# A change to a kernel

A Trainium2 kernel in Tile. Each change is traced through the code before it is run; then its result is given, and at the end why.

## The inputs

From the reference program:

~~~python
D_MODEL = 1024
BATCH = 1
SEQ = 1024
DEPTH = 2
N_HEADS = 8
N_KV_HEADS = 2
HEAD_DIM = 64
ATTN_WIDTH = N_HEADS * HEAD_DIM
KV_WIDTH = N_KV_HEADS * HEAD_DIM
WINDOW = 128
ROT_DIM = HEAD_DIM // 4
ROPE_THETA = 500000.0
HGRN_HEADS = 4
HGRN_HEAD_DIM = 128
HGRN_WIDTH = HGRN_HEADS * HGRN_HEAD_DIM
CHUNK = 64
NORM_EPS = 1e-6
MASK_VALUE = -1e30
SPLITS = (ATTN_WIDTH, KV_WIDTH, KV_WIDTH, ATTN_WIDTH,
          HGRN_WIDTH, HGRN_WIDTH, HGRN_WIDTH, HGRN_WIDTH,
          D_MODEL, D_MODEL)
IN_WIDTH = 2 * ATTN_WIDTH + 2 * KV_WIDTH + 4 * HGRN_WIDTH + 2 * D_MODEL
kernel_name = 'hybrid_swa_sink_hgrn2_gated_merge'
_drawn_inputs = setup_inputs
def setup_inputs(seed: int = 0) -> dict:
    key = jax.random.key(seed)
    ks = jax.random.split(key, 12)
    f32 = jnp.float32
    x = jax.random.normal(ks[0], (BATCH, SEQ, D_MODEL), f32)
    offsets = jax.random.randint(ks[1], (BATCH, 1), 0, 1024, dtype=jnp.int32)
    positions = (jnp.arange(SEQ, dtype=jnp.int32)[None, :] + offsets).astype(jnp.int32)
    norm_w = 1.0 + 0.02 * jax.random.normal(ks[2], (DEPTH, D_MODEL), f32)
    w_in = jax.random.normal(ks[3], (DEPTH, D_MODEL, IN_WIDTH), f32) * D_MODEL ** -0.5
    attn_sinks = 0.5 * jax.random.normal(ks[4], (DEPTH, N_HEADS), f32)
    hgrn_norm_w = 1.0 + 0.02 * jax.random.normal(ks[5], (DEPTH, HGRN_HEAD_DIM), f32)
    w_up_attn = jax.random.normal(ks[6], (DEPTH, ATTN_WIDTH, D_MODEL), f32) * ATTN_WIDTH ** -0.5
    w_up_hgrn = jax.random.normal(ks[7], (DEPTH, HGRN_WIDTH, D_MODEL), f32) * HGRN_WIDTH ** -0.5
    w_out = jax.random.normal(ks[8], (DEPTH, D_MODEL, D_MODEL), f32) * D_MODEL ** -0.5
    lb_logits = 0.1 * jax.random.normal(ks[9], (DEPTH, HGRN_WIDTH), f32)
    final_norm_w = 1.0 + 0.02 * jax.random.normal(ks[10], (D_MODEL,), f32)
    return {'x': x, 'positions': positions, 'norm_w': norm_w, 'w_in': w_in,
            'attn_sinks': attn_sinks, 'hgrn_norm_w': hgrn_norm_w, 'w_up_attn': w_up_attn,
            'w_up_hgrn': w_up_hgrn, 'w_out': w_out, 'lb_logits': lb_logits,
            'final_norm_w': final_norm_w}
def setup_inputs(seed=0):
    import zlib
    import numpy as np
    out = dict(_drawn_inputs(seed))
    spreads = {}
    factors = {'norm_w': 4.126,
     'attn_sinks': 27.08,
     'hgrn_norm_w': 6.191,
     'lb_logits': 8.0,
     'final_norm_w': 8.545}
    for name, (base, spread) in spreads.items():
        noise = np.random.default_rng([zlib.crc32(name.encode()), seed]).standard_normal(out[name].shape)
        drawn = base * np.exp(spread * noise) if base else spread * noise
        out[name] = __import__('jax').numpy.asarray(drawn.astype(out[name].dtype))
    for name, factor in factors.items():
        out[name] = (out[name] * factor).astype(out[name].dtype)
    return out
~~~

## The kernel

This version passes the check below.

~~~python
import math
from contextlib import ExitStack
import numpy as np
import concourse.bass as bass
import concourse.tile as tile
from concourse import mybir
from concourse._compat import with_exitstack
F32 = mybir.dt.float32
F32R = mybir.dt.float32r
I32 = mybir.dt.int32
AF = mybir.ActivationFunctionType
ALU = mybir.AluOpType
AX = mybir.AxisListType
P = 128
T = 1024
D = 1024
DEPTH = 2
NB = T // P
KT = D // P
NH = 8
HD = 64
NHG = 4
EPS = 1e-6
THETA = 500000.0
HALF = 8
IN_W = 5376
OQ, OKV, OZ, OQH, OF, OI, OG, OGA, OGH = 0, 512, 768, 1280, 1792, 2304, 2816, 3328, 4352
NLOW = 5
NSLOT = 38
@with_exitstack
def trunk_kernel(ctx, tc, x, positions, norm_w, w_in, attn_sinks, hgrn_norm_w, w_up_attn,
                 w_up_hgrn, w_out, lb_logits, final_norm_w, c_ident, c_side, c_upper, c_diag, c_lev,
                 c_freq, out):
    nc = tc.nc
    V, S, G, PE = nc.vector, nc.scalar, nc.gpsimd, nc.tensor
    cp = ctx.enter_context(tc.tile_pool(name="cp", bufs=1))
    wp = ctx.enter_context(tc.tile_pool(name="wp", bufs=2))
    sp = ctx.enter_context(tc.tile_pool(name="sp", bufs=NSLOT))
    ap_ = ctx.enter_context(tc.tile_pool(name="ap", bufs=2))
    st = ctx.enter_context(tc.tile_pool(name="st", bufs=3))
    dp = ctx.enter_context(tc.tile_pool(name="dp", bufs=1, space=bass.MemoryType.DRAM))
    pj = ctx.enter_context(tc.tile_pool(name="pj", bufs=3, space=bass.MemoryType.PSUM))
    ps = ctx.enter_context(tc.tile_pool(name="ps", bufs=5, space=bass.MemoryType.PSUM))
    def slot(shape, name, dt=F32):
        return sp.tile(shape, dt, tag="slot", name=name)
    def bank(shape, name):
        return ps.tile(shape, F32, tag="bank", name=name)
    def bcast_row(row, nm):
        t = slot([P, D], nm)
        nc.sync.dma_start(t, row.rearrange("(o d) -> o d", o=1).broadcast_to([P, D]))
        return t
    junk = cp.tile([P, D], F32, name="junk")
    def load_x(b, L):
        xn = slot([P, D], f"x_{L}_{b}")
        nc.sync.dma_start(xn, (x[0] if L == 0 else xd)[b * P:(b + 1) * P])
        return xn
    def load_chunk(w, c0, nm, k=KT, wide=False):
        raw = slot([P, k, P], f"wr_{nm}") if wide else wp.tile([P, k, P], F32, tag="wraw", name=f"wr_{nm}")
        nc.sync.dma_start(raw, w[:, c0:c0 + P].rearrange("(k p) c -> p k c", p=P))
        return raw
    xns = [load_x(b, 0) for b in range(2)]
    wb = bcast_row(norm_w[0], "nw_0")
    ident = cp.tile([P, P], F32, name="ident")
    nc.sync.dma_start(ident, c_ident)
    qkv = [(OQ + j * P, HD ** -0.5) for j in range(4)]
    qkv = [(OKV, 1.0)] + qkv[:2] + [(OKV + P, 1.0)] + qkv[2:]
    raws = [load_chunk(w_in[0], qkv[j][0], f"a0_{j}", wide=j > 1) for j in range(4)]
    xns += [load_x(b, 0) for b in range(2, NB)]
    xd = dp.tile([T, D], F32, name="xd")
    def rsqrt(ssum, n, scale, nm):
        ms = st.tile([P, NB], F32, tag="ms", name=f"ms_{nm}")[:, :n]
        V.tensor_scalar(out=ms, in0=ssum, scalar1=scale, scalar2=EPS, op0=ALU.mult, op1=ALU.add)
        yi = st.tile([P, NB], I32, tag="yi", name=f"yi_{nm}")[:, :n]
        V.tensor_scalar(out=yi, in0=ms.bitcast(I32), scalar1=1, scalar2=None, op0=ALU.logical_shift_right)
        y = st.tile([P, NB], F32, tag="y", name=f"y_{nm}")[:, :n]
        V.tensor_scalar(out=y.bitcast(I32), in0=yi, scalar1=-1.0, scalar2=float(0x5F3759DF),
                        op0=ALU.mult, op1=ALU.add)
        t = st.tile([P, NB], F32, tag="yt", name=f"yt_{nm}")[:, :n]
        for _ in range(3):
            V.tensor_tensor(out=t, in0=y, in1=y, op=ALU.mult)
            V.scalar_tensor_tensor(out=t, in0=t, scalar=-0.5, in1=ms, op0=ALU.mult, op1=ALU.mult)
            V.scalar_tensor_tensor(out=y, in0=t, scalar=1.5, in1=y, op0=ALU.add, op1=ALU.mult)
        return y
    def split_w(raw, nm, shape):
        hi = wp.tile(shape, F32R, tag="whi", name=f"whi_{nm}")
        lo = wp.tile(shape, F32R, tag="wlo", name=f"wlo_{nm}")
        S.copy(hi, raw)
        V.tensor_tensor(out=lo, in0=raw, in1=hi.bitcast(F32), op=ALU.subtract)
        return hi, lo
    def chunk(w, c0, nm, k=KT):
        return split_w(load_chunk(w, c0, nm, k), nm, [P, k, P])
    def proj3(acc, terms):
        n = len(terms)
        for i, (lh, ll, rh, rl) in enumerate(terms):
            PE.matmul(acc, lhsT=ll, rhs=rh, start=i == 0, stop=False)
            PE.matmul(acc, lhsT=lh, rhs=rl, start=False, stop=False)
            PE.matmul(acc, lhsT=lh, rhs=rh, start=False, stop=i == n - 1)
    class HT:
        def __init__(self, nm):
            self.hi = [[slot([P, 2, 512], f"hh_{nm}_{a}_{j}", F32R) for j in range(KT // 2)] for a in range(2)]
            self.lo = [[slot([P, 2, 512], f"hl_{nm}_{a}_{j}", F32R) for j in range(KT // 2)] for a in range(2)]
        def half(self, a, k):
            return self.hi[a][k // 2][:, k % 2], self.lo[a][k // 2][:, k % 2]
        def block(self, b, k):
            a, o = b // 4, (b % 4) * P
            h, l = self.half(a, k)
            return h[:, o:o + P], l[:, o:o + P]
    def norm_scale(xs, wb, nm, pin=False):
        keep = tc.keep_in_program_order if pin else lambda ins: ins
        n = len(xs)
        ss = st.tile([P, NB], F32, tag="ss", name=f"ss_{nm}")[:, :n]
        for j in range(n):
            keep(S.activation(junk, xs[j], AF.Square, accum_out=ss[:, j:j + 1]))
        r = rsqrt(ss, n, 1.0 / D, nm)
        for j in range(n):
            keep(V.scalar_tensor_tensor(out=xs[j], in0=xs[j], scalar=r[:, j:j + 1], in1=wb, op0=ALU.mult,
                                        op1=ALU.mult))
            yield xs[j]
    def norm_blocks(xs, wb, hT, b0, nm):
        norm_turn(norm_scale(xs, wb, nm), hT, b0, nm)
    def norm_turn(ys, hT, b0, nm):
        for b, y in enumerate(ys, b0):
            a, o = b // 4, (b % 4) * P
            for g in range(2):
                tp = bank([P, 4, P], f"tp_{nm}_{b}_{g}")
                for j in range(4):
                    k = 4 * g + j
                    PE.transpose(tp[:, j], y[:, k * P:(k + 1) * P], ident)
                for j in range(2):
                    kp = 2 * g + j
                    hi = hT.hi[a][kp][:, :, o:o + P]
                    S.copy(hi, tp[:, 2 * j:2 * j + 2])
                    V.tensor_tensor(out=hT.lo[a][kp][:, :, o:o + P], in0=tp[:, 2 * j:2 * j + 2],
                                    in1=hi.bitcast(F32), op=ALU.subtract)
    def colsA(wh, wl, hT, nm, use, groups):
        for a, o, n in groups:
            acc = pj.tile([P, n], F32, tag="pj", name=f"pj_{nm}_{a}_{o}")
            terms = []
            for k in range(KT):
                h, l = hT.half(a, k)
                terms.append((wh[:, k], wl[:, k], h[:, o:o + n], l[:, o:o + n]))
            proj3(acc, terms)
            use(a, slice(o, o + n), slice(a * 512 + o, a * 512 + o + n), acc)
    H0, H1 = (0, 0, 512), (1, 0, 512)
    def projA(w, c0, hT, nm, use):
        wh, wl = chunk(w, c0, nm)
        colsA(wh, wl, hT, nm, use, [H0, H1])
    def split_slot(raw, nm, shape):
        hi = slot(shape, f"wh_{nm}", F32R)
        lo = slot(shape, f"wl_{nm}", F32R)
        S.copy(hi, raw)
        V.tensor_tensor(out=lo, in0=raw, in1=hi.bitcast(F32), op=ALU.subtract)
        return hi, lo
    def split_rows(w, c0, n, nm, first=0):
        g = 1024 // n
        res = {}
        for k in range(0, KT, g):
            raw = wp.tile([P, g, n], F32, tag="wraw", name=f"wr_{nm}_{k}")
            nc.sync.dma_start(raw, w[k * P:(k + g) * P, c0:c0 + n].rearrange("(k p) c -> p k c", p=P))
            hi, lo = (split_w if k < first else split_slot)(raw, f"{nm}_{k}", [P, g, n])
            for j in range(g):
                res[k + j] = (hi[:, j], lo[:, j])
        return res
    hT = HT("0")
    for L in range(DEPTH):
        wi = w_in[L]
        tr = []
        def a_chunk(j, w, groups):
            if len(tr) == j:
                tr.append(slot([P, T], f"tr_{L}_{j}"))
            def use(a, o, t, acc):
                S.activation(tr[j][:, t], acc, AF.Copy, scale=qkv[j][1])
            colsA(w[0], w[1], hT, f"a{L}_{j}", use, groups)
        if L == 0:
            hT = HT("0")
            norm_blocks(xns[0:2], wb, hT, 0, "n0_0")
            aw = [split_w(raws[j], f"a0_{j}", [P, KT, P]) for j in range(2)]
            aw += [split_slot(raws[j], f"a0_{j}", [P, KT, P]) for j in range(2, 4)]
            ys = list(norm_scale(xns[2:4], wb, "n0_2", True))
            for j in range(4):
                a_chunk(j, aw[j], [(0, 0, 256)])
            norm_turn(ys, hT, 2, "n0_2")
            ys = list(norm_scale(xns[4:6], wb, "n0_4", True))
            for j in range(4):
                a_chunk(j, aw[j], [(0, 256, 256)])
            norm_turn(ys, hT, 4, "n0_4")
            norm_blocks(xns[6:8], wb, hT, 6, "n0_6")
            for j in range(4):
                a_chunk(j, aw[j], [H1])
            done = 4
            side = cp.tile([P, 2, P], F32, name="side")
            nc.sync.dma_start(side, c_side)
            upper = cp.tile([P, P], I32, name="upper")
            nc.sync.dma_start(upper, c_upper)
            never = cp.tile([P, 1], F32, name="never")
            G.memset(never, -1e30)
            mdiag = cp.tile([P, 32], F32, name="mdiag")
            nc.sync.dma_start(mdiag, c_diag)
            mlev = cp.tile([P, NLOW, 32], I32, name="mlev")
            nc.sync.dma_start(mlev, c_lev)
            freq = cp.tile([P, HALF], F32, name="freq")
            nc.sync.dma_start(freq, c_freq)
            posi = cp.tile([P, NB], I32, name="posi")
            nc.sync.dma_start(posi, positions.rearrange("o (b p) -> p (o b)", p=P))
            sink = cp.tile([P, DEPTH, NH], F32, name="sink")
            nc.sync.dma_start(sink, attn_sinks.rearrange("(o l) h -> o l h", o=1).broadcast_to([P, DEPTH, NH]))
            hnw = cp.tile([P, DEPTH], F32, name="hnw")
            nc.sync.dma_start(hnw, hgrn_norm_w.rearrange("l p -> p l"))
            lbl = cp.tile([P, DEPTH, NHG], F32, name="lbl")
            nc.sync.dma_start(lbl, lb_logits.rearrange("l (h p) -> p l h", p=P))
            lbm = cp.tile([P, NHG], F32, name="lbm")
            tc.keep_in_program_order(V.tensor_tensor(out=lbm, in0=lbl[:, 0], in1=lbl[:, 1], op=ALU.max))
            lbe = cp.tile([P, DEPTH, NHG], F32, name="lbe")
            for l in range(DEPTH):
                V.tensor_tensor(out=lbe[:, l], in0=lbl[:, l], in1=lbm, op=ALU.subtract)
            S.activation(lbe, lbe, AF.Exp)
            lbs = cp.tile([P, NHG], F32, name="lbs")
            V.tensor_tensor(out=lbs, in0=lbe[:, 0], in1=lbe[:, 1], op=ALU.add)
            V.reciprocal(lbs, lbs)
            lsm = cp.tile([P, DEPTH, NHG], F32, name="lsm")
            for l in range(DEPTH):
                V.tensor_tensor(out=lsm[:, l], in0=lbe[:, l], in1=lbs, op=ALU.mult)
            lb = cp.tile([P, DEPTH, NHG], F32, name="lb")
            V.tensor_tensor(out=lb[:, 0], in0=lsm[:, 0], in1=lsm[:, 0], op=ALU.subtract)
            lbc = cp.tile([P, NHG], F32, name="lbc")
            V.tensor_tensor(out=lbc, in0=lsm[:, 0], in1=lsm[:, 1], op=ALU.add)
            V.tensor_tensor(out=lb[:, 1], in0=lbc, in1=lsm[:, 0], op=ALU.subtract)
            oml = cp.tile([P, DEPTH, NHG], F32, name="oml")
            V.tensor_scalar(out=oml, in0=lb, scalar1=-1.0, scalar2=1.0, op0=ALU.mult, op1=ALU.add)
            posf = cp.tile([P, NB], F32, name="posf")
            tc.keep_in_program_order(V.tensor_copy(posf, posi))
            ang = cp.tile([P, NB, HALF], F32, name="ang")
            for b in range(NB):
                V.tensor_scalar(out=ang[:, b], in0=freq, scalar1=posf[:, b:b + 1], scalar2=None, op0=ALU.mult)
            nrn = cp.tile([P, NB, HALF], F32, name="nrn")
            big = 1.5 * 2.0 ** 23
            V.tensor_scalar(out=nrn, in0=ang, scalar1=1.0 / (2.0 * math.pi), scalar2=None, op0=ALU.mult)
            V.tensor_scalar(out=nrn, in0=nrn, scalar1=big, scalar2=None, op0=ALU.add)
            V.tensor_scalar(out=nrn, in0=nrn, scalar1=-big, scalar2=None, op0=ALU.add)
            rest = 2.0 * math.pi
            for bits in (2, 8, 8, 24):
                if bits == 24:
                    c = float(np.float32(rest))
                else:
                    e = math.floor(math.log2(rest))
                    q = 2.0 ** (e - (7 if bits == 8 else 7))
                    c = math.floor(rest / q) * q
                V.scalar_tensor_tensor(out=ang, in0=nrn, scalar=-c, in1=ang, op0=ALU.mult, op1=ALU.add)
                rest -= c
            V.tensor_scalar(out=ang, in0=ang, scalar1=3.1415925, scalar2=-3.1415925, op0=ALU.min, op1=ALU.max)
            cosn = slot([P, NB, P], "cosn")
            G.memset(cosn, 1.0)
            sinn = slot([P, NB, P], "sinn")
            G.memset(sinn, 0.0)
            S.activation(sinn[:, :, HALF:2 * HALF], ang, AF.Sin)
            S.activation(nrn, ang, AF.Sin, scale=0.5)
            V.tensor_scalar(out=sinn[:, :, 0:HALF], in0=sinn[:, :, HALF:2 * HALF], scalar1=-1.0, scalar2=None,
                            op0=ALU.mult)
            V.tensor_copy(sinn[:, :, HD:HD + 2 * HALF], sinn[:, :, 0:2 * HALF])
            V.tensor_tensor(out=nrn, in0=nrn, in1=nrn, op=ALU.mult)
            for j in (0, HALF, HD, HD + HALF):
                V.tensor_scalar(out=cosn[:, :, j:j + HALF], in0=nrn, scalar1=-2.0, scalar2=1.0, op0=ALU.mult,
                                op1=ALU.add)
            cosT = cp.tile([P, T], F32, name="cosT")
            sinT = cp.tile([P, T], F32, name="sinT")
            for src, dst in ((cosn, cosT), (sinn, sinT)):
                for g in range(2):
                    tp = bank([P, 4, P], f"tt_{g}")
                    for j in range(4):
                        PE.transpose(tp[:, j], src[:, 4 * g + j], ident)
                    S.copy(dst[:, g * 512:(g + 1) * 512], tp.rearrange("p j t -> p (j t)"))
            other = [cp.tile([P, T], F32, name=f"other_{j}") for j in range(2)]
            for j in range(2):
                G.memset(other[j], 0.0)
            scT = cp.tile([P, NB, P], F32, name="scT")
            G.memset(scT, 0.0)
        else:
            aw = [chunk(wi, qkv[j][0], f"a{L}_{j}") for j in range(2)]
            for j in range(2):
                a_chunk(j, aw[j], [H0])
            norm_blocks(xnl, wb, hT, 4, f"n{L}_1")
            for j in range(2):
                a_chunk(j, aw[j], [H1])
            done = 2
        LO, HI = slice(0, HD), slice(HD, P)
        qs, ks = [], []
        others, vn = {}, slot([P, NB, P], f"vn_{L}")
        def partner(j):
            if j != 3:
                others[j] = other[(j - j // 3) % 2]
                for r in range(2):
                    for i in range(2):
                        o = r * HD + i * HALF
                        e = r * HD + (1 - i) * HALF
                        nc.sync.dma_start(others[j][o:o + HALF], tr[j][e:e + HALF])
                return
            for g in range(2):
                tp = bank([P, 4, P], f"tv_{L}_{g}")
                for i in range(4):
                    PE.transpose(tp[:, i], tr[3][:, (4 * g + i) * P:(4 * g + i + 1) * P], ident)
                S.copy(vn[:, 4 * g:4 * g + 4], tp)
        def stack(j):
            y, o = slot([P, T], f"y_{L}_{j}"), others[j]
            G.tensor_tensor(out=y, in0=tr[j], in1=cosT, op=ALU.mult)
            V.tensor_tensor(out=o, in0=o, in1=sinT, op=ALU.mult)
            V.tensor_tensor(out=y, in0=y, in1=o, op=ALU.add)
            if j == 0:
                for g, (own, far) in enumerate(((LO, HI), (HI, LO))):
                    ks.append([slot([P, T], f"ks_{L}_{g}_{r}", F32R) for r in range(2)])
                    hi, lo = ks[g][1 - g], ks[g][g]
                    S.copy(hi[own], y[own])
                    V.tensor_tensor(out=lo[own], in0=y[own], in1=hi[own].bitcast(F32), op=ALU.subtract)
                    nc.sync.dma_start(lo[far].bitcast(F32), hi[own].bitcast(F32))
                    nc.sync.dma_start(hi[far].bitcast(F32), lo[own].bitcast(F32))
            else:
                qs.append([slot([P, T], f"qs_{L}_{j}_{r}", F32R) for r in range(2)])
                ql = slot([P, T], f"ql_{L}_{j}", F32R)
                for q, own, far in ((qs[-1][0], LO, HI), (qs[-1][1], HI, LO)):
                    S.copy(q[own], y[own])
                    V.tensor_tensor(out=ql[own], in0=y[own], in1=q[own].bitcast(F32), op=ALU.subtract)
                    nc.sync.dma_start(q[far].bitcast(F32), ql[own].bitcast(F32))
        for j in ([0, 1, 3] if L == 0 else [0, 1]):
            partner(j)
        for j in range(done, 6):
            a_chunk(j, chunk(wi, qkv[j][0], f"a{L}_{j}"), [H0, H1])
            if L == 0 and j == 4:
                stack(0)
                stack(1)
                partner(2)
            elif L == 0:
                stack(2)
            elif j == 2:
                stack(0)
            elif j == 3:
                stack(1)
            elif j == 4:
                stack(2)
            else:
                stack(4)
            partner(j)
        zs = [[slot([P, 2, 512], f"z_{L}_{a}_{j}") for j in range(2)] for a in range(2)]
        zdone, adone = set(), [0, 0]
        probs = {}
        def z(j, w, a):
            def use(a, o, t, acc):
                n = adone[a] * P
                out = zs[a][j // 2][:, j % 2]
                if n:
                    S.activation(acc[:, :n], acc[:, :n], AF.Silu)
                    V.tensor_tensor(out=out[:, :n], in0=acc[:, :n], in1=out[:, :n], op=ALU.mult)
                if n < 512:
                    S.activation(out[:, n:], acc[:, n:], AF.Silu)
                zdone.add((j, a))
            colsA(w[0], w[1], hT, f"z{L}_{j}", use, [(a, 0, 512)])
        def scores(b):
            nm = f"{L}_{b}"
            f = 0 if b else 1
            mx = st.tile([P, NH], F32, tag="mx", name=f"mx_{nm}")
            sm = st.tile([P, NH], F32, tag="sm", name=f"sm_{nm}")
            es = st.tile([P, NH], F32, tag="es", name=f"es_{nm}")
            pr = slot([P, NH, P], f"pr_{nm}")
            qc = slice(b * P, (b + 1) * P)
            kc = slice((b - 1 + f) * P, (b + 1) * P)
            for g in range(2):
                scs = [bank([P, 2, 2, P], f"sc_{nm}_{g}_{r}") for r in range(2)]
                for i in range(2):
                    for r in range(2):
                        PE.matmul(scs[r][:, i, f:].rearrange("p t k -> p (t k)"), lhsT=qs[2 * g + i][r][:, qc],
                                  rhs=ks[g][r][:, kc], start=True, stop=False)
                    for r, own in enumerate((LO, HI)):
                        PE.matmul(scs[r][:, i, f:].rearrange("p t k -> p (t k)"), lhsT=qs[2 * g + i][r][own, qc],
                                  rhs=ks[g][1 - r][own, kc], start=False, stop=True)
                for r in range(2):
                    pv = pr[:, 4 * g:4 * g + 4].rearrange("p (i r) k -> p i r k", r=2)[:, :, r]
                    S.copy(pv, scs[r][:, :, 1])
                    V.copy_predicated(pv, upper.unsqueeze(1).broadcast_to([P, 2, P]),
                                      scs[r][:, :, 0] if b else never.unsqueeze(2).broadcast_to([P, 2, P]))
                V.tensor_reduce(out=mx[:, 4 * g:4 * g + 4], in_=pr[:, 4 * g:4 * g + 4], axis=AX.X, op=ALU.max)
            V.tensor_tensor(out=mx, in0=mx, in1=sink[:, L], op=ALU.max)
            V.tensor_tensor(out=es, in0=sink[:, L], in1=mx, op=ALU.subtract)
            V.tensor_scalar(out=mx, in0=mx, scalar1=-1.0, scalar2=None, op0=ALU.mult)
            S.activation(es, es, AF.Exp)
            for h in range(NH):
                S.activation(pr[:, h], pr[:, h], AF.Exp, bias=mx[:, h:h + 1], accum_out=sm[:, h:h + 1])
            V.tensor_tensor(out=sm, in0=sm, in1=es, op=ALU.add)
            V.reciprocal(sm, sm)
            V.tensor_tensor(out=pr, in0=pr, in1=sm.unsqueeze(2).broadcast_to([P, NH, P]), op=ALU.mult)
            probs[b] = pr
        def values(b):
            nm = f"{L}_{b}"
            pr = probs.pop(b)
            av = bank([P, 4, P], f"av_{nm}")
            for g in range(2):
                tp = bank([P, 2, 2, P], f"tp_{nm}_{g}")
                for j in range(4):
                    PE.transpose(tp[:, j % 2, j // 2], pr[:, 4 * g + j], ident)
                pT = slot([P, 2, 4, P], f"pT_{nm}_{g}")
                for pt in ([0, 1] if b else [1]):
                    V.tensor_tensor(out=pT[:, pt], in0=tp.rearrange("p r i q -> p (r i) q"),
                                    in1=side[:, pt].unsqueeze(1).broadcast_to([P, 4, P]), op=ALU.mult)
                for pt in ([0, 1] if b else [1]):
                    for r in range(2):
                        PE.matmul(av[r * HD:(r + 1) * HD, 2 * g:2 * g + 2].rearrange("p h q -> p (h q)"),
                                  lhsT=vn[:, b if pt else b - 1, g * HD:(g + 1) * HD],
                                  rhs=pT[:, pt, 2 * r:2 * r + 2].rearrange("p h q -> p (h q)"),
                                  start=pt == 0 or b == 0, stop=pt == 1)
            a, o = b // 4, (b % 4) * P
            for j in range(2):
                z = zs[a][j][:, :, o:o + P]
                n = [(2 * j + i, a) in zdone for i in range(2)]
                if n[0] == n[1]:
                    n = [n[0]]
                for i, have in enumerate(n):
                    c = slice(i, i + 1 if len(n) > 1 else 2)
                    if have:
                        V.tensor_tensor(out=z[:, c], in0=av[:, 2 * j:2 * j + 2][:, c], in1=z[:, c], op=ALU.mult)
                    else:
                        S.copy(z[:, c], av[:, 2 * j:2 * j + 2][:, c])
            adone[a] += 1
        for u in range(NB):
            if u % 2 == 0:
                zw = chunk(wi, OZ + u // 2 * P, f"z{L}_{u // 2}")
            z(u // 2, zw, u % 2)
            if u == 0:
                if L == 0:
                    stack(4)
                stack(5)
            if u > 2:
                values(u - 3)
            if u:
                scores(u - 1)
        def split_act(src, nm):
            res = []
            for a in range(2):
                row = []
                for j in range(2):
                    hi = slot([P, 2, 512], f"{nm}h_{a}_{j}", F32R)
                    lo = slot([P, 2, 512], f"{nm}l_{a}_{j}", F32R)
                    S.copy(hi, src[a][j])
                    V.tensor_tensor(out=lo, in0=src[a][j], in1=hi.bitcast(F32), op=ALU.subtract)
                    row.append((hi, lo))
                res.append(row)
            return res
        bt = [[None] * 2 for _ in range(2)]
        for h in range(NHG):
            nm = f"{L}_{h}"
            if h == NHG - 1:
                asp = split_act(zs, f"a{L}")
            f1 = slot([P, T], f"f1_{nm}")
            R = slot([P, T], f"R_{nm}")
            Q = slot([P, T], f"Q_{nm}")
            gs = slot([P, T], f"gs_{nm}")
            def use_f(a, o, t, acc):
                S.activation(f1[:, t], acc, AF.Sigmoid)
                S.activation(R[:, t], acc, AF.Sigmoid, scale=-1.0)
            def use_q(a, o, t, acc):
                S.activation(Q[:, t], acc, AF.Silu)
            def use_g(a, o, t, acc):
                S.activation(gs[:, t], acc, AF.Silu)
            projA(wi, OF + h * P, hT, f"f{nm}", use_f)
            if h:
                finish_head()
            if h == 0:
                values(NB - 3)
                scores(NB - 1)
            projA(wi, OQH + h * P, hT, f"qh{nm}", use_q)
            if h == 0:
                values(NB - 2)
                values(NB - 1)
                wis = split_rows(wi, OI, 512, f"i{L}")
                it = [slot([P, NB, P], f"i_{L}_{j}") for j in range(NHG)]
                for b in range(NB):
                    acc = pj.tile([P, 512], F32, tag="pj", name=f"pi_{L}_{b}")
                    proj3(acc, [hT.block(b, k) + wis[k] for k in range(KT)])
                    for j in range(NHG):
                        if j % 2:
                            S.copy(it[j][:, b], acc[:, j * P:(j + 1) * P])
                        else:
                            V.tensor_copy(it[j][:, b], acc[:, j * P:(j + 1) * P])
            V.tensor_scalar(out=f1, in0=f1, scalar1=oml[:, L, h:h + 1], scalar2=lb[:, L, h:h + 1],
                            op0=ALU.mult, op1=ALU.add)
            V.tensor_scalar(out=R, in0=R, scalar1=oml[:, L, h:h + 1], scalar2=None, op0=ALU.mult)
            def low(lv):
                for c in range(NB):
                    for q in range(4):
                        o = c * P + q * 32
                        PE.matmul(lv[q * 32:(q + 1) * 32, c], lhsT=R[:, o:o + 32], rhs=Q[:, o:o + 32],
                                  start=True, stop=True)
            tab = slot([P, T], f"tab_{nm}")
            F = f1
            off = 0
            def grow(hh):
                nonlocal F, off
                n = T // (2 * hh)
                Fv = F[:, 0:2 * n].rearrange("p (n j) -> p n j", j=2)
                Qv = Q.rearrange("p (n j e) -> p n j e", j=2, e=hh)
                Rv = R.rearrange("p (n j e) -> p n j e", j=2, e=hh)
                V.tensor_tensor(out=Qv[:, :, 1], in0=Qv[:, :, 1], in1=Fv[:, :, 0:1].broadcast_to([P, n, hh]),
                                op=ALU.mult)
                V.tensor_tensor(out=Rv[:, :, 0], in0=Rv[:, :, 0], in1=Fv[:, :, 1:2].broadcast_to([P, n, hh]),
                                op=ALU.mult)
                Fn = tab[:, off:off + n]
                V.tensor_tensor(out=Fn, in0=Fv[:, :, 0], in1=Fv[:, :, 1], op=ALU.mult)
                off += n
                F = Fn
            acc = ap_.tile([P, NB, 32], F32, tag="acc", name=f"acc_{nm}", bufs=1)
            lvs = bank([P, 2, NB, 32], f"lv_{nm}_0")
            low(lvs[:, 0])
            V.tensor_tensor(out=Q, in0=Q, in1=f1, op=ALU.mult)
            V.tensor_tensor(out=acc, in0=lvs[:, 0], in1=mdiag.unsqueeze(1).broadcast_to([P, NB, 32]), op=ALU.mult)
            for lv in range(NLOW):
                j = (lv + 1) % 2
                if j == 0:
                    lvs = bank([P, 2, NB, 32], f"lv_{nm}_{lv + 1}")
                low(lvs[:, j])
                V.copy_predicated(acc, mlev[:, lv].unsqueeze(1).broadcast_to([P, NB, 32]), lvs[:, j])
                grow(1 << lv)
            for q in range(4):
                G.tensor_copy(scT[q * 32:(q + 1) * 32, :, q * 32:(q + 1) * 32], acc[q * 32:(q + 1) * 32])
            l32 = bank([P, NB, 32], f"l32_{nm}")
            for c in range(NB):
                for q in (0, 2):
                    o = c * P + q * 32
                    PE.matmul(l32[q * 32:(q + 1) * 32, c], lhsT=R[:, o:o + 32], rhs=Q[:, o + 32:o + 64],
                              start=True, stop=True)
            for q in (0, 2):
                S.copy(scT[q * 32:(q + 1) * 32, :, (q + 1) * 32:(q + 2) * 32], l32[q * 32:(q + 1) * 32])
            grow(32)
            l64 = bank([P, NB, 64], f"l64_{nm}")
            for c in range(NB):
                o = c * P
                PE.matmul(l64[0:64, c], lhsT=R[:, o:o + 64], rhs=Q[:, o + 64:o + 128], start=True, stop=True)
            S.copy(scT[0:64, :, 64:128], l64[0:64])
            grow(64)
            kn = slot([P, NB, P], f"kn_{nm}")
            for g in range(2):
                tp = bank([P, 4, P], f"tn_{nm}_{g}")
                for j in range(4):
                    PE.transpose(tp[:, j], R[:, (4 * g + j) * P:(4 * g + j + 1) * P], ident)
                S.copy(kn[:, 4 * g:4 * g + 4], tp)
            SS = slot([P, NB, P], f"S_{nm}")
            for g in range(2):
                kv = bank([P, 4, P], f"kv_{nm}_{g}")
                n = 4 if g == 0 else 3
                for j in range(n):
                    c = 4 * g + j
                    PE.matmul(kv[:, j], lhsT=kn[:, c], rhs=it[h][:, c], start=True, stop=True)
                for j in range(n):
                    c = 4 * g + j
                    if c == 0:
                        V.tensor_copy(SS[:, 1], kv[:, 0])
                    else:
                        V.scalar_tensor_tensor(out=SS[:, c + 1], in0=SS[:, c], scalar=F[:, c:c + 1],
                                               in1=kv[:, j], op0=ALU.mult, op1=ALU.add)
            ot = slot([P, NB, P], f"o_{nm}")
            so = st.tile([P, NB], F32, tag="so", name=f"so_{nm}")
            pos_ = []
            for g in range(2):
                po = bank([P, 4, P], f"po_{nm}_{g}")
                for j in range(4):
                    c = 4 * g + j
                    PE.matmul(po[:, j], lhsT=scT[:, c], rhs=it[h][:, c], start=True, stop=c == 0)
                    if c:
                        PE.matmul(po[:, j], lhsT=Q[:, c * P:(c + 1) * P], rhs=SS[:, c], start=False, stop=True)
                S.copy(ot[:, 4 * g:4 * g + 4], po)
                sq = tab[:, 0:512].rearrange("p (j v) -> p j v", j=4)
                S.activation(sq, ot[:, 4 * g:4 * g + 4], AF.Square)
                V.tensor_reduce(out=so[:, 4 * g:4 * g + 4], in_=sq, axis=AX.X, op=ALU.add)
            ro = rsqrt(so, NB, 1.0 / P, f"o{nm}")
            V.tensor_tensor(out=ot, in0=ot, in1=ro.unsqueeze(2).broadcast_to([P, NB, P]), op=ALU.mult)
            projA(wi, OG + h * P, hT, f"g{nm}", use_g)
            def finish_head(h=h, nm=nm, ot=ot, gs=gs):
                for a in range(2):
                    if h % 2 == 0:
                        bt[a][h // 2] = slot([P, 2, 512], f"b_{L}_{a}_{h // 2}")
                    tp = bank([P, 4, P], f"tb_{nm}_{a}")
                    for j in range(4):
                        PE.transpose(tp[:, j], ot[:, 4 * a + j], ident)
                    V.scalar_tensor_tensor(out=bt[a][h // 2][:, h % 2], in0=tp.rearrange("p j q -> p (j q)"),
                                           scalar=hnw[:, L:L + 1], in1=gs[:, a * 512:(a + 1) * 512],
                                           op0=ALU.mult, op1=ALU.mult)
        def up_chunk(w, m, nm):
            raw = wp.tile([P, 4, 2 * P], F32, tag="wraw", name=f"wr_{nm}")
            nc.sync.dma_start(raw, w[:, m * P:(m + 2) * P].rearrange("(k p) c -> p k c", p=P))
            return split_w(raw, nm, [P, 4, 2 * P])
        def up(a, j, w, src, dst, nm):
            acc = pj.tile([P, 512], F32, tag="pj", name=f"pu_{nm}")
            c = slice(j * P, (j + 1) * P)
            proj3(acc, [(w[0][:, k, c], w[1][:, k, c], src[a][k // 2][0][:, k % 2], src[a][k // 2][1][:, k % 2])
                        for k in range(4)])
            S.copy(dst, acc)
        u1 = [slot([P, T], f"u1_{L}_{m}") for m in range(KT)]
        for m in range(0, KT, 2):
            w = up_chunk(w_up_attn[L], m, f"ua{L}_{m}")
            for j in range(2):
                for a in range(2):
                    up(a, j, w, asp, u1[m + j][:, a * 512:(a + 1) * 512], f"ua{L}_{m + j}_{a}")
            if m == 0:
                finish_head()
        bsp = split_act(bt, f"b{L}")
        u2 = [[slot([P, 2, 512], f"u2_{L}_{a}_{j}") for j in range(4)] for a in range(2)]
        for a in range(2):
            for m in range(0, KT, 2):
                w = up_chunk(w_up_hgrn[L], m, f"uh{L}_{a}_{m}")
                for j in range(2):
                    up(a, j, w, bsp, u2[a][m // 2][:, j], f"uh{L}_{a}_{m + j}")
        mg = [[None] * KT for _ in range(2)]
        for m in range(KT):
            def use_a(a, o, t, acc, m=m):
                S.activation(acc, acc, AF.Sigmoid)
                V.tensor_tensor(out=u1[m][:, t], in0=acc, in1=u1[m][:, t], op=ALU.mult)
            def use_h(a, o, t, acc, m=m):
                u = u2[a][m // 2][:, m % 2]
                S.activation(acc, acc, AF.Sigmoid)
                V.tensor_tensor(out=u, in0=acc, in1=u, op=ALU.mult)
                V.tensor_tensor(out=u, in0=u, in1=u1[m][:, t], op=ALU.add)
                g = slot([P, 2, 512], f"mg_{L}_{m}_{a}", F32R)
                S.copy(g[:, 0], u)
                V.tensor_tensor(out=g[:, 1], in0=u, in1=g[:, 0].bitcast(F32), op=ALU.subtract)
                mg[a][m] = g
            projA(wi, OGA + m * P, hT, f"ga{L}_{m}", use_a)
            projA(wi, OGH + m * P, hT, f"gh{L}_{m}", use_h)
        last = L == DEPTH - 1
        def load_wo(n, nm):
            return split_rows(w_out[L], n * 512, 512, f"o{L}_{n}_{nm}", 0 if n else 4)
        if last:
            wo = [load_wo(0, "l")]
            xns = [load_x(b, L) for b in range(4)]
            wo.append(load_wo(1, "l"))
            wb = bcast_row(final_norm_w, "fnw")
            def part(b, n, acc, ks):
                a, o = b // 4, (b % 4) * P
                for k in ks:
                    lh, ll = mg[a][k][:, 0, o:o + P], mg[a][k][:, 1, o:o + P]
                    PE.matmul(acc, lhsT=ll, rhs=wo[n][k][0], start=k == 0, stop=False)
                    PE.matmul(acc, lhsT=lh, rhs=wo[n][k][1], start=False, stop=False)
                    PE.matmul(acc, lhsT=lh, rhs=wo[n][k][0], start=False, stop=k == KT - 1)
            sums = {}
            def add(b, n, acc):
                xn = xns[b][:, n * 512:(n + 1) * 512]
                V.tensor_tensor(out=xn, in0=acc, in1=xn, op=ALU.add)
                if n == 0:
                    sums[b] = st.tile([P, 2], F32, tag="fs", name=f"fs_{b}", bufs=5)
                S.activation(junk[:, n * 512:(n + 1) * 512], xn, AF.Square, accum_out=sums[b][:, n:n + 1])
            def finish(b):
                V.tensor_tensor(out=sums[b][:, 0:1], in0=sums[b][:, 0:1], in1=sums[b][:, 1:2], op=ALU.add)
                r = rsqrt(sums[b][:, 0:1], 1, 1.0 / D, f"fin_{b}")
                for n in range(2):
                    c = slice(n * 512, (n + 1) * 512)
                    V.scalar_tensor_tensor(out=xns[b][:, c], in0=xns[b][:, c], scalar=r, in1=wb[:, c],
                                           op0=ALU.mult, op1=ALU.mult)
                    nc.sync.dma_start(out[0, b * P:(b + 1) * P, c], xns[b][:, c])
            accs = [pj.tile([P, 512], F32, tag="pj", name=f"po_{L}_{j}_0") for j in range(3)]
            accs.append(bank([P, 512], f"po_{L}_3_0"))
            for k in range(0, KT, 2):
                for b in range(4):
                    part(b, 0, accs[b], (k, k + 1))
            for b in range(4):
                add(b, 0, accs[b])
            for b in range(NB):
                if b > 3:
                    xns.append(load_x(b, L))
                for n in ([1] if b < 4 else [0, 1]):
                    acc = pj.tile([P, 512], F32, tag="pj", name=f"po_{L}_{b}_{n}")
                    part(b, n, acc, range(KT))
                    add(b, n, acc)
                finish(b)
        else:
            wb = bcast_row(norm_w[L + 1], f"nw_{L + 1}")
            hT = HT(f"{L + 1}")
            for a in range(2):
                xns = [load_x(4 * a + j, L) for j in range(4)]
                for n in range(2):
                    accs = [pj.tile([P, 512], F32, tag="pj", name=f"po_{L}_{a}_{n}_{j}") for j in range(3)]
                    accs.append(bank([P, 512], f"po_{L}_{a}_{n}_3"))
                    for k in range(0, KT, 2):
                        nm = f"o{L}_{a}_{n}_{k}"
                        raw = wp.tile([P, 2, 512], F32, tag="wraw", name=f"wr_{nm}")
                        nc.sync.dma_start(raw, w_out[L][k * P:(k + 2) * P, n * 512:(n + 1) * 512]
                                          .rearrange("(k p) c -> p k c", p=P))
                        wh, wl = split_w(raw, nm, [P, 2, 512])
                        for j in range(4):
                            for i in range(2):
                                lh = mg[a][k + i][:, 0, j * P:(j + 1) * P]
                                ll = mg[a][k + i][:, 1, j * P:(j + 1) * P]
                                PE.matmul(accs[j], lhsT=ll, rhs=wh[:, i], start=k + i == 0, stop=False)
                                PE.matmul(accs[j], lhsT=lh, rhs=wl[:, i], start=False, stop=False)
                                PE.matmul(accs[j], lhsT=lh, rhs=wh[:, i], start=False, stop=k + i == KT - 1)
                    for j in range(4):
                        xn = xns[j][:, n * 512:(n + 1) * 512]
                        V.tensor_tensor(out=xn, in0=accs[j], in1=xn, op=ALU.add)
                    if (a, n) == (1, 0):
                        norm_blocks(xnl, wb, hT, 0, f"n{L + 1}_0")
                for j in range(4):
                    b = 4 * a + j
                    nc.sync.dma_start(xd[b * P:(b + 1) * P], xns[j])
                xnl = xns
def _constants():
    p = np.arange(P)
    past = p[:, None] > p[None, :]
    side = np.stack([past, ~past], axis=1).astype(np.float32)
    upper = (p[None, :] > p[:, None]).astype(np.int32)
    s, t = (p % 32)[:, None], np.arange(32)[None, :]
    diag = (s == t).astype(np.float32)
    lev = np.stack([(s // (2 * h) == t // (2 * h)) & (s % (2 * h) < h) & (t % (2 * h) >= h)
                    for h in (1, 2, 4, 8, 16)], axis=1).astype(np.int32)
    freq = np.power(np.float32(THETA), -np.arange(HALF, dtype=np.float32) * np.float32(2.0 / 16)).astype(np.float32)
    return {"c_ident": np.eye(P, dtype=np.float32), "c_side": side, "c_upper": upper, "c_diag": diag, "c_lev": lev,
            "c_freq": np.ascontiguousarray(np.broadcast_to(freq, (P, HALF)))}
_INS = ["x", "positions", "norm_w", "w_in", "attn_sinks", "hgrn_norm_w", "w_up_attn", "w_up_hgrn",
        "w_out", "lb_logits", "final_norm_w"]
_OUTS = [((1, T, D), "float32")]
def kernel(**inputs):
    import concourse.bacc as _bacc
    from concourse.bass_utils import run_bass_kernel_spmd as _run
    nc = _bacc.Bacc("TRN2", target_bir_lowering=False, num_devices=1)
    given = {n: inputs[n] for n in _INS}
    given.update(_constants())
    arrays, args = {}, []
    for name, a in given.items():
        a = np.ascontiguousarray(a)
        arrays[f"in_{name}_dram"] = a
        args.append(nc.dram_tensor(f"in_{name}_dram", a.shape, mybir.dt.from_np(a.dtype), kind="ExternalInput").ap())
    for i, (shape, dtype) in enumerate(_OUTS):
        dt = mybir.dt.from_np(np.dtype(dtype))
        args.append(nc.dram_tensor(f"out_{i}_dram", shape, dt, kind="ExternalOutput").ap())
    with tile.TileContext(nc) as tc:
        trunk_kernel(tc, *args)
    r = _run(nc, [arrays], core_ids=[0])
    return r.results[0]["out_0_dram"]
~~~

## The check

Each version is built for the chip and then run in the instruction-level simulator with its race detector on. The run must end, and the outputs must be finite and agree with the reference within bounds. A version can fail by a data race, a semaphore race, a deadlock, NaN or inf, wrong values, a read of memory that it has not written, or a refusal by the build. The simulator fills memory that was never written with NaN and refuses most reads of bytes that still belong to an earlier tile. Tile gives a tile its slot at its first write; tiles of one tag take their slots in the order in which the code first writes them, while other ready work may be reordered; a deadlock over slots is found when the kernel is built.

## Change 1, to the kernel above

~~~diff
--- before.py
+++ after.py
@@ -356,8 +356,6 @@
             nm = f"{L}_{b}"
             f = 0 if b else 1
             mx = st.tile([P, NH], F32, tag="mx", name=f"mx_{nm}")
-            sm = st.tile([P, NH], F32, tag="sm", name=f"sm_{nm}")
-            es = st.tile([P, NH], F32, tag="es", name=f"es_{nm}")
             pr = slot([P, NH, P], f"pr_{nm}")
             qc = slice(b * P, (b + 1) * P)
             kc = slice((b - 1 + f) * P, (b + 1) * P)
@@ -377,6 +375,12 @@
                                       scs[r][:, :, 0] if b else never.unsqueeze(2).broadcast_to([P, 2, P]))
                 V.tensor_reduce(out=mx[:, 4 * g:4 * g + 4], in_=pr[:, 4 * g:4 * g + 4], axis=AX.X, op=ALU.max)
             V.tensor_tensor(out=mx, in0=mx, in1=sink[:, L], op=ALU.max)
+            probs[b] = (pr, mx)
+        def softmax(b):
+            nm = f"{L}_{b}"
+            pr, mx = probs[b]
+            sm = st.tile([P, NH], F32, tag="sm", name=f"sm_{nm}")
+            es = st.tile([P, NH], F32, tag="es", name=f"es_{nm}")
             V.tensor_tensor(out=es, in0=sink[:, L], in1=mx, op=ALU.subtract)
             V.tensor_scalar(out=mx, in0=mx, scalar1=-1.0, scalar2=None, op0=ALU.mult)
             S.activation(es, es, AF.Exp)
@@ -385,10 +389,9 @@
             V.tensor_tensor(out=sm, in0=sm, in1=es, op=ALU.add)
             V.reciprocal(sm, sm)
             V.tensor_tensor(out=pr, in0=pr, in1=sm.unsqueeze(2).broadcast_to([P, NH, P]), op=ALU.mult)
-            probs[b] = pr
         def values(b):
             nm = f"{L}_{b}"
-            pr = probs.pop(b)
+            pr, _ = probs.pop(b)
             av = bank([P, 4, P], f"av_{nm}")
             for g in range(2):
                 tp = bank([P, 2, 2, P], f"tp_{nm}_{g}")
@@ -417,6 +420,13 @@
                     else:
                         S.copy(z[:, c], av[:, 2 * j:2 * j + 2][:, c])
             adone[a] += 1
+        def attend(u):
+            if u > 3:
+                values(u - 4)
+            if 0 < u <= NB:
+                scores(u - 1)
+            if 1 < u <= NB + 1:
+                softmax(u - 2)
         for u in range(NB):
             if u % 2 == 0:
                 zw = chunk(wi, OZ + u // 2 * P, f"z{L}_{u // 2}")
@@ -425,10 +435,7 @@
                 if L == 0:
                     stack(4)
                 stack(5)
-            if u > 2:
-                values(u - 3)
-            if u:
-                scores(u - 1)
+            attend(u)
         def split_act(src, nm):
             res = []
             for a in range(2):
@@ -457,16 +464,15 @@
                 S.activation(Q[:, t], acc, AF.Silu)
             def use_g(a, o, t, acc):
                 S.activation(gs[:, t], acc, AF.Silu)
-            projA(wi, OF + h * P, hT, f"f{nm}", use_f)
-            if h:
-                finish_head()
+            for u, (c, n, use) in enumerate(((OF, "f", use_f), (OQH, "qh", use_q))):
+                w = chunk(wi, c + h * P, f"{n}{nm}")
+                for a, half in enumerate((H0, H1)):
+                    colsA(w[0], w[1], hT, f"{n}{nm}", use, [half])
+                    if h == 0:
+                        attend(NB + 2 * u + a)
+                if h and u == 0:
+                    finish_head()
             if h == 0:
-                values(NB - 3)
-                scores(NB - 1)
-            projA(wi, OQH + h * P, hT, f"qh{nm}", use_q)
-            if h == 0:
-                values(NB - 2)
-                values(NB - 1)
                 wis = split_rows(wi, OI, 512, f"i{L}")
                 it = [slot([P, NB, P], f"i_{L}_{j}") for j in range(NHG)]
                 for b in range(NB):
~~~

### Trace

1. The hunks, in the diff's order.
- `scores`: the `sm` and `es` tiles (pool `st`, 3 bufs, `[P, NH]`) are no longer made there.
- `scores` now ends with `probs[b] = (pr, mx)`. A new `softmax(b)` holds the rest: `es`, negated `mx`, the exps, `sm`, and the scaling of `pr`.
- `values` unpacks `pr, _ = probs.pop(b)`.
- New `attend(u)`: `values(u - 4)`, `scores(u - 1)`, `softmax(u - 2)`, each under a range test. The z loop calls it.
- h loop: the two `projA` calls become `chunk` plus `colsA` per half, with `attend(8)` to `attend(11)` between halves at h = 0. `finish_head` follows the f projection for h > 0.
- Touched: tags `mx`, `sm`, `es`, `slot` (38 bufs), `bank` (5 bufs), `pj`, `wraw`, `whi`/`wlo`.

2. Does every block go through all three stages, in order? `attend(u)` runs for u = 0..7 in the z loop, then `NB + 2 * u + a` gives 8, 9, 10, 11. Scores: u = 1..8 gives blocks 0..7. Softmax: u = 2..9 gives 0..7. Values: u = 4..11 gives 0..7. Block 0 is scored at 1, normalised at 2, consumed at 4. Block 7 is scored at 8, normalised at 9, consumed at 11. `probs` has each key before it is read, and the tuple is unpacked in both readers. Coverage is complete.

3. Are three `mx` slots enough? At `attend(u)`, `scores(u-1)` writes a new `mx` while `mx` of u-2 waits for its softmax. Two are live, and a third may overlap with the tail of the exps. `sm` and `es` live only inside one softmax. The bound of 3 holds.

4. Does the z merge still match? `values` reads `zdone`, and `z` reads `adone[a]`. At u, z precedes `attend(u)`. Take u = 6: z(3, 0) runs after values(0) and values(1) (attend 4 and 5), so n = 256; the first 256 columns of `out` hold attention output and are multiplied, the rest receive silu. `values(2)` then finds (2,0) and (3,0) both done. At u = 7, z(3, 1) sees `adone[1]` = 0 because values(4) has not run, so all 512 columns receive silu. At u = 4, z(2,0) sees 0, and values(0) then meets (2,0) done and (3,0) not done, which the two-way `n` handles column by column. This closes.

5. Do the closures in the h loop see the right objects? `use` in the new inner loop is `use_f` or `use_q`; each `colsA` calls it at once, so late binding does no harm. The loop variable `u` is not used by a deferred closure, and `finish_head` binds h, nm, ot, gs as defaults. `chunk` for f and qh is written once and read by both halves, as `projA` did. Closed.

6. How many `slot` tiles are alive in the attention phase of L = 0? Each slot holds up to 4 KiB, and each tile counted here is one slot.
- `HT`: `hi` 2 × 4 and `lo` 2 × 4, so 16. The HT made before the loop is never written and takes nothing. This set is read later by the f, q, i, g, ga and gh projections.
- `ks`: 2 groups × 2, so 4. `qs`: stacks 1, 2, 4, 5 × 2, so 8. All are read last by `scores(7)`, since every block slices all four `qs` pairs and all `ks`.
- `vn`: 1, read until `values(7)`.
- `zs`: 2 × 2, so 4, read by `split_act` at h = 3.
The `tr`, `y`, `ql`, `cosn`, `sinn`, x, norm weight and a-weight tiles have had their last reads by the early z steps. Sum of the long-lived: 16 + 12 + 1 + 4 = 33. That leaves 5.

7. What do the remaining 5 hold inside the z loop? At u = 7, `values(3)` begins with `pr` of 3, 4, 5 live: 36, plus two `pT` is 38. It fits. `pr_3` is then released, and `scores(6)` takes its `pr`. After `attend(7)` the live `pr` tiles are 4, 5 and 6: 33 + 3 = 36.

8. What happens at the first half of the f projection? `use_f` executes `S.activation(f1[:, t], ...)` and `S.activation(R[:, t], ...)`. These are the first writes of `f1` and `R`, so each takes a slot: 38 of 38. Both stay live past `attend(11)`. `attend(8)` then starts with `values(4)`, which needs `pT = slot(...)`, first written by `V.tensor_tensor(out=pT[:, pt], ...)`. That would be a 39th tile. Can one of the 38 be released first?

9. Candidates for release before `pT_0_4_0`:
- `ks`/`qs` are released only after `scores(7)`. It follows `values(4)` in `attend(8)`, and its matmuls write tiles of tag `bank`, which are first written after `av` of block 4, whose own first write reads `pT_0_4_0`.
- `pr_5` and `pr_6` wait for `values(5)` and `values(6)`, later still, which write their own `pT`.
- `f1` and `R` are read after the second half, in `grow` and `low`, with `Q` and `tab` first written later in the tag.
- `vn`, `zs` and `hT` are needed later.
- `pr_4` is the one open question: its readers are the eight transposes in `values(4)`, and these read no `pT`.

10. Can all eight transposes of `pr_4` finish before `pT_0_4_0` exists? The first four write `tp_..._0`. The last four write `tp_..._1`, a `bank` tile. In the code's order of first writes for tag `bank`, `tp_..._0` comes first, then `av`, whose first write is the g = 0 matmul `PE.matmul(av[...], ..., rhs=pT[:, pt, ...])`, then `tp_..._1`. Tiles of one tag are first written in code order, so `tp_..._1` comes after `av`, and `av` needs `pT_0_4_0`. The transposes of `pr[:, 4..7]` therefore stand behind `pT_0_4_0`, which waits for a slot that `pr_4` would free. The ring is closed: `pT` → release of `pr_4` → `tp_1` → `av` → `pT`.

11. Does the same count pass for the code before the change? There, `values(5)` came after f with `pr` 5 and 6: 33 + 2 + 2 = 37, and `pT` makes 38; the second `pT` reuses the first once its matmuls end. `Q` came after `scores(7)`, and by `values(6)` the 12 `ks`/`qs` slots were free. The count agrees with the constant 38 exactly, so the one extra `pr` of the longer pipeline (three live instead of two) is what exceeds it.

12. Remaining places, briefly. PSUM: `scores` uses four banks in turn and `values` three, both unchanged. Operands of `softmax` are the same instructions with the same memories. The `pT` use of `side` and the b = 0 case are unchanged. No data or value fault was found.

13. Weighing: numerics and ordering hold on paper, but the slot demand at `attend(8)` in layer 0 is 39 of 38, with no release reachable under the order of first writes. It does not depend on timing, since the first writes of one tag keep code order. The forecast is a slot deadlock found when the kernel is built, at `pT` of block 4.

Verdict before the run: it deadlocks (chance of passing: 4 in 100).

### Result

The version deadlocked.

~~~text
DeadlockException: Deadlock detected!
Tile wr_i0_4_1999 (needed by I-2000, InstDMACopy from kernel.py::159) is waiting for a slot of tag 'wraw' of pool 'wp' (bufs=2); all of that tag's slots are held by wr_i0_0_1987, wr_i0_2_1993.
Tile pT_0_4_0_1735 (needed by I-1736, InstTensorTensor from kernel.py::402) is waiting for a slot of tag 'slot' of pool 'sp' (bufs=38); all of that tag's slots are held by R_0_0_1693, f1_0_0_1692, hh_0_0_0_124, hh_0_0_1_125, hh_0_0_2_126, hh_0_0_3_127, hh_0_1_0_128, hh_0_1_1_129, hh_0_1_2_130, hh_0_1_3_131, hl_0_0_0_132, hl_0_0_1_133, hl_0_0_2_134, hl_0_0_3_135, hl_0_1_0_136, hl_0_1_1_137, hl_0_1_2_138, hl_0_1_3_139, ks_0_0_0_888, ks_0_0_1_889, ks_0_1_0_894, ks_0_1_1_895, pr_0_4_1432, pr_0_5_1542, pr_0_6_1644, qs_0_1_0_904, qs_0_1_1_905, qs_0_2_0_984, qs_0_2_1_985, qs_0_4_0_1037, qs_0_4_1_1038 [cut]
If the tiles on a line above must be live at the same time, raise bufs= for their tag or give some of them another tag.
  line 733, in kernel: with tile.TileContext(nc) as tc:
~~~

## Trying a fix

Steps 8 to 10 found it: `pT_0_4_0` waits for tag `slot`, bufs=38, with `f1_0_0`, `R_0_0` and `pr_0_4` to `pr_0_6` among the printed holders; the list is cut. The setting lines put `colsA` before `attend(8)`. A repair must run `attend(8)` before `f1` and `R` are written.

~~~diff
--- before.py
+++ after.py
@@ -468,7 +468,7 @@
                 w = chunk(wi, c + h * P, f"{n}{nm}")
                 for a, half in enumerate((H0, H1)):
-                    colsA(w[0], w[1], hT, f"{n}{nm}", use, [half])
                     if h == 0:
                         attend(NB + 2 * u + a)
+                    colsA(w[0], w[1], hT, f"{n}{nm}", use, [half])
                 if h and u == 0:
                     finish_head()
~~~

`attend(8)` now meets 33 + 3 tiles, and two `pT` make 38. `pr_4` then goes, `pr_7` enters, and `scores(7)` frees the 12 `ks`/`qs` slots, with `f1` and `R` behind `pr_7` in the tag. Later values stages have room, and `wis` follows them. Layer 1 counts alike, and all z halves are done before `values(4)`. The count of 38 has no margin, and a fault beyond the old deadlock could still show, but none is seen. Chance of passing: 88 in 100.

The patched version passed the check.

The run confirms that calling `attend` before each `colsA` half removes the slot deadlock, layer 1 included; the patched version was not run on a chip. The patch cures the fault and keeps all three stages. It gives up the projection half between `attend(7)` and `attend(8)`, and the q projection's last half now follows `attend(11)`. That a repair must move `attend(8)` was too strict. The `g` loop of `values` is another place: both `tp` groups before the first `pT` would let `pr` go earlier, untested. The count of 38 at the patched `attend(8)` also takes both `pT` as live together; the second can follow in the first one's slot, so that point needs only 37.

## Why change 1 failed

The rule comes from the check's text: tiles of one tag are first written in code order, so a tile that waits for a slot holds back every later tile of its tag, even one whose work would free slots. Before the change, two `pr` were live across the first f projection instead of three. That left one slot for `pT`, and the second `pT` could follow in the first one's slot once its matmuls had ended.

On a chip. The build stops while the instructions are being ordered, so no program exists and nothing reaches a chip.

The trace in hindsight. Steps 8 to 10 decided it, and the message bears them out: its 31 printed holders plus, by the code, two more `qs`, `vn` and four `zs` make 38, as steps 6 to 8 count. The result settles the question that step 9 left open, an early release of `pr_4`, as step 10 argued. That steps 3 to 5 raise no further fault fits the patched version, which keeps the same stages and passes.

To carry over. When a software pipeline gains a stage, count the tiles of each shared tag at the point where the next phase makes its first writes, with the extra in-flight tile included, and check whether any holder can be released before the next tile in tag order is written.
